# A change to a kernel

A Trainium2 kernel in raw Bass. Each change is traced through the code before it is run; then its result is given, and at the end why.

## The inputs

From the reference program:

~~~python
D_MODEL = 1024
BATCH = 1
SEQ = 512
DEPTH = 2
GRID_W = 64
CTX_LEN = 256
N_MIXERS = 4
N_PER_TYPE = tuple(len(range(m, DEPTH, N_MIXERS)) for m in range(N_MIXERS))
NORM_EPS = 1e-6
CHUNK = 64
HG_DK = 128
HG_HEADS = D_MODEL // HG_DK
HG_DV = D_MODEL // HG_HEADS
HG_WIDTH = HG_HEADS * HG_DK
AT_HD = 64
AT_HEADS = D_MODEL // AT_HD
AT_KV_HEADS = AT_HEADS // 4
AT_GROUP = AT_HEADS // AT_KV_HEADS
AT_Q_DIM = AT_HEADS * AT_HD
AT_KV_DIM = AT_KV_HEADS * AT_HD
AT_QKV_DIM = AT_Q_DIM + 2 * AT_KV_DIM
AT_WINDOW = 128
AT_BLOCK = 128
ROPE_BASE = 10000.0
AXIS_DIM = AT_HD // 2
RT_DK = 256
RT_HEADS = D_MODEL // RT_DK
RT_DV = 2 * RT_DK
RT_QK_DIM = RT_HEADS * RT_DK
RT_V_DIM = RT_HEADS * RT_DV
RT_IN_DIM = 2 * RT_QK_DIM + 2 * RT_V_DIM
RW_HEAD = 64
RW_HEADS = D_MODEL // RW_HEAD
RW_DECAY_LORA = max(32, int(round(1.8 * D_MODEL ** 0.5 / 32)) * 32)
RW_AAA_LORA = max(32, int(round(1.8 * D_MODEL ** 0.5 / 32)) * 32)
RW_GN_EPS = 64e-5
D_FF = 2816
F32 = jnp.float32
~~~

The reference program's inputs, by name, type and shape:

~~~text
x: float32 [1, 512, 1024]
c: float32 [1, 1024]
ctx: float32 [1, 256, 1024]
c_ctx: float32 [1024]
ada_w: float32 [2, 1024, 6144]
ada_b: float32 [2, 6144]
norm1_g: float32 [2, 1024]
norm2_g: float32 [2, 1024]
ffn_w_up: float32 [2, 1024, 5632]
ffn_conv_w: float32 [2, 3, 3, 2816]
ffn_conv_b: float32 [2, 2816]
ffn_w_down: float32 [2, 2816, 1024]
hg_w_in: float32 [1, 1024, 5120]
hg_lb_logits: float32 [3, 1024]
hg_norm_g: float32 [1, 128]
hg_w_out: float32 [1, 1024, 1024]
at_w_qkv: float32 [1, 1024, 1536]
at_b_qkv: float32 [1, 1536]
at_sink: float32 [1, 16]
at_w_out: float32 [1, 1024, 1024]
rt_w_in: float32 [0, 1024, 6144]
rt_decay_exp: float32 [0, 2, 4]
rt_w_out: float32 [0, 2048, 1024]
rw_mix: float32 [0, 6, 1024]
rw_w_rkv: float32 [0, 3, 1024, 1024]
rw_w0: float32 [0, 2, 1024]
rw_w1: float32 [0, 2, 1024, 64]
rw_w2: float32 [0, 2, 64, 1024]
rw_a0: float32 [0, 2, 1024]
rw_a1: float32 [0, 2, 1024, 64]
rw_a2: float32 [0, 2, 64, 1024]
rw_g1: float32 [0, 1024, 160]
rw_g2: float32 [0, 160, 1024]
rw_k_k: float32 [0, 1024]
rw_k_a: float32 [0, 1024]
rw_r_k: float32 [0, 16, 64]
rw_ln_w: float32 [0, 1024]
rw_ln_b: float32 [0, 1024]
rw_w_out: float32 [0, 1024, 1024]
final_norm_g: float32 [1024]
~~~

## The kernel

This version passes the check below. Parts that the changes do not touch are left out, as marked.

~~~python
from contextlib import ExitStack
import concourse.bass as bass
from concourse import mybir
F32 = mybir.dt.float32
F32R = mybir.dt.float32r
BF16 = mybir.dt.bfloat16
U8 = mybir.dt.uint8
ALU = mybir.AluOpType
ACT = mybir.ActivationFunctionType
AX = mybir.AxisListType
P = 128
D = 1024
KC = D // P
CTX, LAT = 256, 512
TOK = CTX + LAT
# ... lines 16 to 19 left out
GROUPS = (8, 8, 6)
HEADS = 8
GRID_H, GRID_W = LAT // 64, 64
EPS = 1e-6
LEVELS = 7
# ... lines 25 to 27 left out
assert sum(GROUPS) == FC
# ... lines 29 to 31 left out
T_HG, T_HGO = 0, 5 * HEADS
T_FF0 = T_HGO + KC + 2
FF_TILES = 2 * FC + len(GROUPS) * KC
T_AT = T_FF0 + FF_TILES
T_ATO = T_AT + 12
T_FF1 = T_ATO + KC
STEPS = T_FF1 + FF_TILES
TILES = STEPS - 2
# ... lines 40 to 46 stand in the diff
NB = 3
AHEAD = 2
ADDED = KC - 3
SH1, SC1, G1, SH2, SC2, G2 = range(6)
SMALL = {}
_at = 0
for _n, _w in (("c", 2 * KC), ("ada_b", 96), ("n1", 16), ("n2", 16), ("conv", 10 * (2 * FC + 1)),
               ("lb", 24), ("hgn", 1), ("bqkv", 12), ("sink", 16), ("fin", 8)):
    SMALL[_n] = (_at, _at + _w)
# ... lines 56 to 63 stand in the diff
        self.n = base
    def add(self, n=1):
        self.n += n
        return self
    def now(self, back=0):
        return self.n - back
# ... lines 70 to 75 left out
def trunk(nc, small_in, x_in, ada_in, w_in, ident_in, masks_in, rope_in, rot_in, tri_in, out):
    ctx = ExitStack()
    with ctx:
        def sb(name, shape, dt=F32, scope=ctx):
            return scope.enter_context(nc.sbuf_tensor(name, shape, dt))
        def sem(name):
            return ctx.enter_context(nc.semaphore(name))
        X = sb("X", [P, KC, TOK])
        with ExitStack() as s:
# ... lines 85 to 87 left out
        HH = sb("HH", [P, KC, TOK], F32R)
        HL = sb("HL", [P, KC, TOK], F32R)
        Y = sb("Y", [P, KC, TOK])
        with ExitStack() as s:
            WR = [sb(f"WR{i}", [P, KC, P], F32, s) for i in range(NB)]
        WL = [sb(f"WL{i}", [P, KC, P], F32R) for i in range(NB)]
        WH = [sb(f"WH{i}", [P, KC, P], F32R) for i in range(NB)]
# ... lines 95 to 100 stand in the diff
        ones = sb("ones", [P, 1])
        eps_t = sb("eps_t", [P, 1])
        sqrt_set = sb("sqrt_set", [P, 1])
        masks = sb("masks", [P, LEVELS + 1, P], U8)
# ... lines 105 to 109 left out
        lbt = sb("lbt", [P, 4, HEADS])
        oml = sb("oml", [P, HEADS])
        lbv = sb("lbv", [P, HEADS])
# ... lines 113 to 115 left out
        def part(name):
            a, b = SMALL[name]
            return small[:, a:b]
        c_in = part("c").rearrange("p (k v) -> p k v", v=2)
        ada_b = part("ada_b")
        norm_g = {0: part("n1").rearrange("p (l k) -> p l k", l=2), 1: part("n2").rearrange("p (l k) -> p l k", l=2)}
        conv = part("conv").rearrange("p (n t) -> p n t", t=10)
        hgn = part("hgn")
        bqkv = part("bqkv")
        fin_g = part("fin")
# ... lines 126 to 128 left out
        with ExitStack() as s:
            FD = [sb(f"FD{i}", [P, 2, TOK], F32, s) for i in range(2)]
            KK = [sb(f"KK{i}", [P, 2, TOK], F32, s) for i in range(2)]
            QQ = [sb(f"QQ{i}", [P, 2, TOK], F32, s) for i in range(2)]
            Q = sb("Q", [P, TOK], F32, s)
# ... lines 134 to 148 left out
        with ExitStack() as s:
            KH = [sb(f"KH{i}", [P, TOK], F32R, s) for i in range(2)]
            KO = [sb(f"KO{i}", [P, TOK], F32R, s) for i in range(2)]
            QH = [sb(f"QH{i}", [P, 4, LAT], F32R, s) for i in range(2)]
            QO = [sb(f"QO{i}", [P, 4, LAT], F32R, s) for i in range(2)]
# ... lines 154 to 166 left out
        SLOT = [ctx.enter_context(nc.psum_tensor(f"slot{i}", [P, 1024], F32)) for i in range(2)]
        MA = ctx.enter_context(nc.psum_tensor("MA", [P, 1024], F32))
        MB = ctx.enter_context(nc.psum_tensor("MB", [P, 1024], F32))
        LAT_SLOTS = [t[:, a:a + LAT] for t in (SLOT[0], SLOT[1], MA) for a in (0, 512)]
        NS = len(LAT_SLOTS)
        mask_stage = Y[:, 6:8, :].rearrange("p c t -> p (c t)")[:, 0:(LEVELS + 1) * P]
# ... lines 173 to 176 left out
        HEAD_STD, HEAD_RSTD = RF[0:64, 0:TOK // 2], RF[0:64, TOK // 2:TOK]
        small_in_done, rope_done = sem("small_in_done"), sem("rope_done")
        x_in_done = [sem(f"x_in_done{i}") for i in range(4)]
        ident_in_done, masks_in_done = sem("ident_in_done"), sem("masks_in_done")
        ada0_in = [sem(f"ada0_in{i}") for i in range(ADA_FIRST)]
        ada0_used = sem("ada0_used")
        w_in_done = [sem(f"w_in_done{i}") for i in range(NB)]
        piece_in = [sem(f"piece_in{i}") for i in range(4)]
        w_hi_done, w_split = sem("w_hi_done"), sem("w_split")
        tile_done = sem("tile_done")
        evacuated = [sem(f"evacuated{i}") for i in range(2)]
        slot_free = [sem(f"slot_free{i}") for i in range(NS)]
        pair_used = sem("pair_used")
        sig_ready, silu_ready, lb_shifted = sem("sig_ready"), sem("silu_ready"), sem("lb_shifted")
        ada_copied, ada_turned, ada_ready = sem("ada_copied"), sem("ada_turned"), sem("ada_ready")
        sq_ready, sq_added = sem("sq_ready"), sem("sq_added")
        ss_ready, std_ready = sem("ss_ready"), sem("std_ready")
        rstd_ready, rstd_spread = sem("rstd_ready"), sem("rstd_spread")
        normed, hi_ready, lo_ready = sem("normed"), sem("hi_ready"), sem("lo_ready")
        dve_step = sem("dve_step")
        gate_sig = sem("gate_sig")
# ... lines 198 to 204 stand in the diff
        fin_done, fin_added = sem("fin_done"), sem("fin_added")
        o_done, o_squared, o_evac, y_ready = sem("o_done"), sem("o_squared"), sem("o_evac"), sem("y_ready")
        conv_done, gelu_done, g_hi, g_lo = sem("conv_done"), sem("gelu_done"), sem("g_hi"), sem("g_lo")
        taps_ready = sem("taps_ready")
        rope_sum, rope_hi, roped = sem("rope_sum"), sem("rope_hi"), sem("roped")
        nsink_ready, edge_ready = sem("nsink_ready"), sem("edge_ready")
        at_scores, row_max, probs_ready, probs_scaled = sem("at_scores"), sem("row_max"), sem("probs_ready"), sem("probs_scaled")
        sink_col, rden_ready = sem("sink_col"), sem("rden_ready")
        p_turned, pt_ready, last_ready, pv_done, at_out = sem("p_turned"), sem("pt_ready"), sem("last_ready"), sem("pv_done"), sem("at_out")
        out_scaled, out_sent = sem("out_scaled"), sem("out_sent")
        BACK, FORE = 0, 1
        def ada_row(n):
            return row0 if n < ADA_FIRST else RB if n < ADA_FIRST + HEADS else row2
        def first_weights(q):
            part = AR0[:, :, :, :] if q == 0 else AD0[:, 4 * q - 4:4 * q, :, :]
            return part.rearrange("p a b o -> p (a b o)").rearrange("p (f n k o) -> p f n k o", f=2, n=4, k=2)
        def of_level(t, at, tokens, s):
            whole = t[:, :, :]
            return bass.AP(whole.tensor, whole.offset + at, [list(whole.ap[0]), [2 * s, tokens // (2 * s)], [TOK + s, 2], [1, s]])
        def half(t, plane, s, which):
            return t[:, plane, :].rearrange("p (n two s) -> p n two s", two=2, s=s)[:, :, which, :]
        def total(t, plane, s, which):
# ... lines 227 to 232 stand in the diff
            first = max(bi - 1, 0)
            return first, min(bi + 1, LAT // P - 1) - first + 1
        UNITS = [(i, bi, r, half) for i in range(2) for bi in range(LAT // P) for r in range(4) for half in range(2)]
        PAIRS = len(UNITS) // 2
# ... lines 237 to 239 left out
        def chunks(u):
            return 2 + window(UNITS[u][1])[1]
        def fifths(u):
            return sum(1 for j in range(0, u, 4) if chunks(j) == 5)
# ... lines 244 to 246 left out
        def pieces_after():
            after, n, t = {}, 4 * ADA_FIRST, 5
            for h in range(HEADS - 1):
# ... lines 250 to 252 left out
            t = T_FF0 + 4
            for g, chunks in enumerate(GROUPS):
# ... lines 255 to 266 left out
        def _(sp):
            sp.dma_start(small[:, :], small_in).then_inc(small_in_done, 16)
            sp.dma_start(ident[:, :], ident_in).then_inc(ident_in_done, 16)
            for i in range(4):
                sp.dma_start(X[:, 2 * i:2 * i + 2, :], x_in[:, 2 * i:2 * i + 2, :]).then_inc(x_in_done[i], 16)
            for q in range(ADA_FIRST):
                for f in range(2):
                    g = 2 * f + q // 2
                    at = (q % 2) * 256
                    for k in range(2):
                        cols = ada_in[4 * g:4 * g + 4].rearrange("n p o -> p n o")[:, :, 512 * k + at:512 * k + at + 256]
                        sp.dma_start(first_weights(q)[:, f, :, k, :], cols).then_inc(ada0_in[q], 16)
                if q == 0:
                    for t in range(2):
                        sp.dma_start(WR[t][:, :, :], w_in[t]).then_inc(w_in_done[t], 16)
            sp.dma_start(WR[2][:, :, :], w_in[2]).then_inc(w_in_done[2], 16)
            sp.dma_start(mask_stage, masks_in).then_inc(masks_in_done, 16)
            n = 4 * ADA_FIRST
            def load_piece(n):
                i = n - 4 * ADA_FIRST
                if i >= 4:
                    sp.wait_ge(pair_used, i // 2 - 1)
                sp.dma_start(AR[i % 4][:, :, :], ada_in[n].rearrange("p (f o) -> p f o", f=2)).then_inc(piece_in[i % 4], 16)
            def weights(t):
                if T_AT < t < T_AT + 6:
                    return w_in[T_AT - 2 + AT_ORDER[t - T_AT]]
                if T_FF0 < t < T_FF0 + 3:
                    return w_in[T_FF0 - 2 + (2 if t == T_FF0 + 1 else 1)]
                if t < T_HGO:
                    return w_in[t]
                if t < T_HGO + KC:
# ... lines 298 to 307 stand in the diff
                if t == T_AT + 2:
                    for s in range(2):
                        sp.wait_ge(evacuated[s], T_AT // 2)
                    sp.dma_start(rope[:, :, :], rope_in).then_inc(rope_done, 16)
                    sp.dma_start(rotm[:, :], rot_in).then_inc(rope_done, 16)
                    sp.dma_start(tri[:, :, :], tri_in).then_inc(rope_done, 16)
            for c in range(KC):
                sp.wait_ge(out_scaled, c + 1)
                sp.dma_start(out[:, c, :], Y[:, c, CTX:TOK]).then_inc(out_sent, 16)
            sp.wait_ge(out_sent, 16 * KC)
        @block.gpsimd
        def _(pool):
            def split_heads():
                for h in range(HEADS - 1):
                    pool.wait_ge(early_hi, h + 1)
                    pool.tensor_tensor(HL[:, h, :], Y[:, h, :], HH[:, h, :].bitcast(F32), ALU.subtract).then_inc(early_lo, 1)
# ... lines 324 to 333 stand in the diff
                for u in range(len(UNITS)):
                    i, bi, r, part = UNITS[u]
                    hd, n = i * 8 + part * 4 + r, chunks(u)
                    if u == 2 * LEAD:
                        pool.wait_ge(tile_done, T_AT + 12)
                    if u >= NPB:
                        pool.wait_ge(p_turned, u - NPB + 1)
                    pool.tensor_scalar(PB[u % NPB][:, n * P:n * P + 1], nsink[:, hd:hd + 1], 1.0, 0.0, ALU.mult, ALU.add).then_inc(sink_col, 1)
                    if u >= 3:
                        scaled_probs(u - 3)
                for u in range(len(UNITS) - 3, len(UNITS)):
                    scaled_probs(u)
            def scaled_probs(u):
                n = chunks(u) * P
                pool.wait_ge(rden_ready, u + 1)
# ... lines 349 to 354 stand in the diff
            turn = nc.tensor.transpose
            tile, rows, pieces, stats, sums, squares, parts = Tally(), Tally(), Tally(), Tally(), Tally(), Tally(), Tally()
            def chunk(c):
                return slice(PC0 + c * P, PC0 + (c + 1) * P)
            def begin_tile(s):
                assert tile.now() % 2 == s
                tile.add()
                pe.wait_ge(w_split, tile.now())
                if tile.some(2):
                    pe.wait_ge(evacuated[s], tile.half(2))
# ... lines 365 to 381 stand in the diff
                for k in range(kn):
                    products(s, half, k, hi, lo, kn, hg)
            def first_tiles(tokens, tokens1=None, hg=False):
                for s in range(2):
# ... lines 386 to 388 left out
                for k in range(KC):
                    pe.wait_ge(lo_ready, done + k + 1)
                    for s in range(2):
                        for half in range(2) if (tokens, tokens1 or tokens)[s] == TOK else (1,):
                            products(s, half, k, HH, HL, hg=hg)
            def full_tile(s, tokens, hi, lo, kn=KC, hg=False):
                begin_tile(s)
                if tokens == TOK and not hg:
                    for k in range(kn):
                        both_halves(s, k, hi, lo, kn)
                    return
                if tokens == TOK:
                    half_tile(s, 0, hi, lo, kn, hg)
                half_tile(s, 1, hi, lo, kn, hg)
# ... lines 403 to 414 left out
            def ada_turn():
                pe.wait_ge(ada_copied, rows.now())
                if rows.some(1):
                    pe.wait_ge(ada_ready, rows.now(1))
                turn(MB[:, 512:512 + P], ada_row(rows.now(1))[:, 0:P], ident[:, :]).then_inc(ada_turned, 1)
# ... lines 420 to 425 left out
            def ada_pair(k):
# ... lines 427 to 430 left out
                ada_products(lambda f: AR[(i + f // 2) % 4][:, f % 2, :], k).then_inc(pair_used, 1)
# ... lines 432 to 442 left out
            def ring_tile(dst, kind=None, freed=0, pair=None):
                tile.add()
                pe.wait_ge(w_split, tile.now())
                if kind is not None:
                    pe.wait_ge(evacuated[kind], T_FF0 // 2 + freed)
# ... lines 448 to 461 left out
            def square_sums(first, upto=ADDED, ring=SQ):
                sums.add(upto)
                pe.wait_ge(sq_added, sums.now())
# ... lines 465 to 481 left out
            def norm_pe(first, more=True):
                pe.wait_ge(ada_ready, rows.now())
# ... lines 484 to 508 left out
            def level_scores(b, n):
# ... lines 510 to 520 left out
                for c in range(NCH):
                    for j in range(P // w):
                        i = 1 - j if n == LEVELS - 1 else j
                        at, to = c * P + i * w, c * P + j * w
# ... lines 525 to 536 left out
            def key_value(b, n_units=0):
                pe.wait_ge(kq_final, head.now())
                pe.wait_ge(ada_ready, rows.now())
# ... lines 540 to 580 left out
            def head_step(b, parity, tail=True):
# ... lines 582 to 607 left out
                for n in range(10):
# ... lines 609 to 611 left out
                    half_tile(s, n % 2, HH, HL, hg=True)
                    between(n)
            def last_head_step(b):
                key_value(1 - b, 1)
                out_units(3)
                outputs(1 - b)
# ... lines 618 to 624 stand in the diff
                head_spread()
                out_units(6)
                pe.wait_ge(y_ready, head.now())
                head.add()
# ... lines 629 to 643 left out
            units = [(0, 0), (1, 0), (0, 1), (1, 1)] + [(0, k) for k in range(2, EARLY)] + [(1, k) for k in range(2, EARLY)]
            units += [(t, k) for t in range(2, KC) for k in range(EARLY)]
            def out_units(n):
                for _ in range(n):
                    t, k = units.pop(0)
                    if k == 0:
                        begin_tile(t % 2)
                    if t == 0:
                        pe.wait_ge(early_lo, k + 1)
# ... lines 653 to 661 stand in the diff
                    last.then_inc(tile_done, 2)
            def first_steps(k, slots=(0, 1)):
                pe.wait_ge(lo_ready, k + 1)
                for s in slots:
                    if k == 0:
                        begin_tile(s)
                    for part in range(2):
                        products(s, part, k, HH, HL, hg=True)
# ... lines 670 to 705 left out
            pe.wait_ge(early_lo, HEADS - 1)
            pe.wait_ge(w_split, T_HGO + KC + 1)
            for c in range(2):
                pe.wait_ge(evacuated[c], (T_HGO + KC) // 2)
                last_heads(c, EARLY)
            pe.wait_ge(w_split, T_FF0)
# ... lines 712 to 777 left out
            def at_turn(u):
                _, bi, r, part = UNITS[u]
# ... lines 780 to 782 left out
                for c in range(4):
                    last = turn(SLOT[0][:, 512 * part + c * P:512 * part + (c + 1) * P], PB[u % NPB][:, c * P:(c + 1) * P], ident[:, :])
                if chunks(u) == 5:
                    if u % 4 == 0 and fifths(u):
                        pe.wait_ge(last_ready, fifths(u))
                    at = (2 * (r % 2) + part) * P
                    last = turn(SLOT[1][:, at:at + P], PB[u % NPB][:, 4 * P:5 * P], ident[:, :])
                last.then_inc(p_turned, 1)
            def at_values(v, cs):
                i, bi, _, _ = UNITS[8 * v]
# ... lines 793 to 800 left out
                for c in cs:
                    for part in range(2):
                        hp = slice(64 * part, 64 * part + 64)
                        probs = PT[v % 2][part][:, c, :, :] if c < 4 else PT5[v % 2][:, :, part, :]
                        last = mm(SLOT[1][hp, 512:1024], AV[i][:, at[c], hp], probs, start=(c == 0), stop=(c == n + 1))
                if cs[-1] == n + 1:
                    last.then_inc(pv_done, 1)
# ... lines 808 to 816 stand in the diff
                for _ in range(2):
                    tile.add()
                    pe.wait_ge(w_split, tile.now())
                pe.wait_ge(row_max, len(UNITS))
# ... lines 821 to 827 left out
            def at_out_tile(t):
                tile.add()
                pe.wait_ge(w_split, tile.now())
# ... lines 831 to 865 left out
            def lat_begin():
                tile.add()
                pe.wait_ge(w_split, tile.now())
                f = lat.now()
                lat.add()
                if f >= NS:
                    pe.wait_ge(slot_free[f % NS], f // NS)
                return f, tile.now(1)
# ... lines 874 to 882 stand in the diff
                gated.add(2)
                for g, n in enumerate(GROUPS):
                    if g == 0:
                        both = [lat_begin() for _ in range(2)]
                        done = parts.now()
                        parts.add(KC)
                        for k in range(KC):
                            pe.wait_ge(lo_ready, done + k + 1)
                            for opened in both:
                                lat_products(opened, k, KC, HH, HL)
                    for _ in range(2 * n - 2 * (g == 0)):
                        opened = lat_begin()
                        for k in range(KC):
                            lat_products(opened, k, KC, HH, HL)
# ... lines 897 to 914 left out
        def _(act):
            go = nc.scalar.activation
            tile, squares, norms, stats = Tally(), Tally(), Tally(), Tally()
            his, added = Tally(), Tally()
            high = Tally()
            def split_high(last):
# ... lines 921 to 927 stand in the diff
                tile.add()
                act.wait_ge(tile_done, tile.now())
            act.wait_ge(small_in_done, 16)
            go(sig_c[:, :, :], c_in, ACT.Sigmoid).then_inc(sig_ready, 1)
            act.wait_ge(lb_shifted, 1)
            go(lbt[:, 0:3, :], lbt[:, 0:3, :], ACT.Exp).then_inc(sig_ready, 1)
            def skip_tiles(n):
                split_high(tile.now() + n - 1 + AHEAD)
# ... lines 936 to 944 left out
            def square(c, t):
                if c >= 2:
                    act.wait_ge(sq_added, added.now() + max(1, c - 2))
                go(SQ[c % 2][:, t], X[:, c, t], ACT.Square).then_inc(sq_ready, 1)
            def norm_act(tokens, shift, tiles=None, ring=None):
                t = slice(TOK - tokens, TOK)
                for c in range(KC if tiles is not None else 0):
# ... lines 952 to 958 stand in the diff
                            act.wait_ge(evacuated[c % 2], T_FF0 // 2)
                        elif ring is None:
                            act.wait_ge(evacuated[c % 2], tiles // 2 + c // 2 + 1)
                        else:
                            act.wait_ge(slot_free[(ring + c) % NS], (ring + c) // NS + 1)
                    square(c, t)
# ... lines 965 to 976 stand in the diff
                        last = go(HH[:, c, to], NT[c % 2][:, to], ACT.Identity, bias=ada[:, shift + c, v:v + 1])
                    last.then_inc(hi_ready, 1)
            def ada_copy():
                rows.add()
                act.wait_ge(pair_used, rows.times(2, -2 * ADA_FIRST))
                go(ada_row(rows.now(1))[:, 0:P], MB[:, 0:P], ACT.Copy).then_inc(ada_copied, 1)
            rows = Tally(ADA_FIRST)
            def mixer_hi(tokens, first=0):
                t = slice(TOK - tokens, TOK)
                for c in range(first, KC):
                    go(HH[:, c, t], Y[:, c, t], ACT.Copy).then_inc(hi_ready, 1)
            head = Tally()
            def decays(b, plane, s):
                next_tile()
                go(FD[b][:, plane, :], SLOT[s][:, HG0:HG1], ACT.Sigmoid)
                go(KK[b][:, 1 - plane, :], SLOT[s][:, HG0:HG1], ACT.Sigmoid, scale=-1.0).then_inc(evacuated[s], 1)
            def query(s, h):
                next_tile()
                go(Q[:, :], SLOT[s][:, HG0:HG1], ACT.Copy, scale=oml[:, h:h + 1]).then_inc(evacuated[s], 1)
            mixes, scores = Tally(), Tally()
            def mix_keys(b, n):
# ... lines 998 to 1001 left out
                if n or scores.some():
                    act.wait_ge(scores_done, scores.times(LEVELS + 1, n))
# ... lines 1004 to 1007 left out
            def values(s):
                next_tile()
                go(VT[:, :], SLOT[s][:, HG0:HG1], ACT.Copy).then_inc(evacuated[s], 1)
            def gate(s, h):
                next_tile()
                go(Y[:, h, :], SLOT[s][:, HG0:HG1], ACT.Sigmoid).then_inc(gate_sig, 1)
            def value_copy(b):
                act.wait_ge(v_turned, head.now())
                go(V[:, :], MB[:, PC0:PE0], ACT.Copy).then_inc(v_ready, 1)
            def key_copies():
                for n, (dst, src) in enumerate(((RF, MB), (RB, MA))):
                    act.wait_ge(k_turned, head.times(2, n - 1))
                    go(dst[:, :], src[:, PC0:PE0], ACT.Copy).then_inc(kt_ready, 1)
            def output_copies():
                act.wait_ge(o_done, head.now())
                go(RF[:, :], MB[:, PC0:PE0], ACT.Square).then_inc(o_squared, 1)
                go(V[:, :], MB[:, PC0:PE0], ACT.Copy, scale=hgn).then_inc(o_evac, 1)
            def head_hi(h):
                act.wait_ge(y_ready, h + 1)
                go(HH[:, h, :], Y[:, h, :], ACT.Copy).then_inc(early_hi, 1)
# ... lines 1028 to 1090 left out
            for c in range(KC):
                if c % 2 == 0:
                    act.wait_ge(x_in_done[c // 2], 16)
                if c >= 4:
                    act.wait_ge(sq_added, max(1, c - 4))
# ... lines 1096 to 1099 left out
            def row_copy(g):
                act.wait_ge(ada0_used, g + 1)
                go(ada_row(g)[:, 0:P], MB[:, 0:P], ACT.Copy).then_inc(ada_copied, 1)
# ... lines 1103 to 1132 left out
            act.wait_ge(y_ready, HEADS)
            mixer_hi(TOK, HEADS - 1)
            tile.add(KC + 2)
            def feed_forward(tokens):
                freed.add(2)
                def body(i, adds, begin=False):
                    for b in range(2):
                        u = SLOT[1] if begin and 2 * i + b in (1, 2) else SLOT[0]
                        if begin:
                            split_high(tile.now() + AHEAD)
                            tile.add()
                            act.wait_ge(tile_done, T_FF0 + U_TILES[2 * i + b] + 1)
# ... lines 1145 to 1163 left out
                        go(GH[:, i * 2 + b:i * 2 + b + 1, t0:TOK].rearrange("p o t -> p (o t)"), ACC[b][:, t0:TOK], ACT.Copy).then_inc(g_hi, 1)
# ... lines 1165 to 1173 left out
            def lat_feed_forward():
                freed.add(2)
                lat = Tally()
                def spread_out(b):
                    split_high(tile.now() + AHEAD)
                    tile.add()
                    act.wait_ge(tile_done, tile.now())
# ... lines 1181 to 1191 left out
                def gate_chunk(i, b, back):
# ... lines 1193 to 1196 left out
                    go(GH[:, i, CTX:TOK], ACC[b][:, CTX:TOK], ACT.Copy).then_inc(g_hi, 1)
# ... lines 1198 to 1214 left out
            def raw(s, j):
# ... lines 1216 to 1220 left out
                go(RAW[n % 2][:, :], SLOT[s][:, PL0:PE0], ACT.Identity, bias=bqkv[:, j:j + 1]).then_inc(evacuated[s], 1)
            def rounded(i, j):
                act.wait_ge(rope_sum, 5 * i + j + 1)
                dst = KH[i][:, CTX:TOK] if j == 0 else QH[i][:, j - 1, :]
                go(dst, RAW[(5 * i + j) % 2][:, :], ACT.Copy).then_inc(rope_hi, 1)
            def value_copy_at(i, src):
                vals.add()
                act.wait_ge(v_turned, vals.now())
                go(AV[i][:, :, :], src[:, PC0:PE0].rearrange("p (c f) -> p c f", f=P), ACT.Copy).then_inc(v_ready, 1)
            def new_values(i):
                next_tile()
                go(AVT[:, :], SLOT[1][:, PC0:PE0], ACT.Identity, bias=bqkv[:, i * 6 + 5:i * 6 + 6]).then_inc(evacuated[1], 1)
# ... lines 1233 to 1260 left out
            def early_out_hi(c):
                act.wait_ge(at_out, BLOCKS // 2)
                go(QH[0][:, c, :], Y[:, c, CTX:TOK], ACT.Copy).then_inc(hi_ready, 1)
            def at_copy(u):
                _, _, r, part = UNITS[u]
                v = u // 8
                act.wait_ge(p_turned, u + 1)
                if v >= 2 and u % 8 == 0:
                    act.wait_ge(pv_done, v - 1)
                go(PT[v % 2][part][:, :, r, :], SLOT[0][:, 512 * part:512 * part + 512].rearrange("p (c q) -> p c q", q=P), ACT.Copy).then_inc(pt_ready, 1)
            def attention():
                for k in range(PAIRS):
# ... lines 1273 to 1276 left out
                    for u in range(2 * k + 2 * LEAD, min(2 * k + 2 * LEAD + 2, len(UNITS))):
# ... lines 1278 to 1288 left out
            norm_act(LAT, None, STEPS - KC, ring=FF_TILES - KC)
        @block.vector
        def _(dve):
            tt, ts, stt, cp = nc.vector.tensor_tensor, nc.vector.tensor_scalar, nc.vector.scalar_tensor_tensor, nc.vector.tensor_copy
            tile, steps, rows, stats = Tally(), Tally(), Tally(), Tally()
            squares, added, his, spreads = Tally(), Tally(), Tally(), Tally()
            low = Tally()
            def split_low(last):
                while low.now() <= min(last, STEPS - 1):
                    t, k = low.now(), depth(low.now())
                    if t in POOL_LOWS:
                        low.add()
                        continue
# ... lines 1302 to 1308 stand in the diff
                ins.then_inc(dve_step, 1)
            def settle():
                dve.wait_ge(dve_step, steps.now())
            def link(ins):
# ... lines 1313 to 1318 left out
            lb = part("lb").rearrange("p (l h) -> p l h", l=3)
            link(tt(lbt[:, 3, :], lb[:, 0, :], lb[:, 1, :], ALU.max))
            link(tt(lbt[:, 3, :], lbt[:, 3, :], lb[:, 2, :], ALU.max))
            for n in range(3):
                last = tt(lbt[:, n, :], lb[:, n, :], lbt[:, 3, :], ALU.subtract)
# ... lines 1324 to 1326 left out
            tt(silu_w[:, :, 0:2], c_in, sig_c[:, :, :], ALU.mult).then_inc(silu_ready, 1)
            dve.wait_ge(sig_ready, 2)
            link(tt(lbt[:, 3, :], lbt[:, 0, :], lbt[:, 1, :], ALU.add))
            link(tt(lbt[:, 3, :], lbt[:, 3, :], lbt[:, 2, :], ALU.add))
            link(nc.vector.reciprocal(lbt[:, 3, :], lbt[:, 3, :]))
            link(tt(lbv[:, :], lbt[:, 0, :], lbt[:, 3, :], ALU.mult))
            link(ts(oml[:, :], lbv[:, :], -1.0, 1.0, ALU.mult, ALU.add))
            def ada_add(j):
                dve.wait_ge(ada_turned, rows.now())
                tt(ada[:, j:j + 4, :], MB[:, 512:512 + P].rearrange("p (m x) -> p m x", x=32)[:, :, 0:2],
                   ada_b[:, j:j + 4].unsqueeze(2).to_broadcast([P, 4, 2]), ALU.add).then_inc(ada_ready, 1)
            def add_square(c, tokens, upto=ADDED, ring=SQ):
# ... lines 1339 to 1342 left out
                if c > 1:
                    dve.wait_ge(sq_added, added.now())
                added.add()
                tt(SSQ[:, t], ring[0][:, t] if c == 1 else SSQ[:, t], ring[c % len(ring)][:, t], ALU.add).then_inc(sq_added, 1)
# ... lines 1347 to 1358 left out
            def second_low():
                low.add()
                dve.wait_ge(w_split, 1)
                split_low(1)
            def first_norm():
                squares.add(KC)
                def quarter(q):
                    rows.add()
                    dve.wait_ge(ada_turned, rows.now())
# ... lines 1368 to 1370 left out
                    tt(made, turned, bias.unsqueeze(3).to_broadcast([P, 2, 2, 2]), ALU.add).then_inc(ada_ready, 1)
                    dve.wait_ge(ada_ready, rows.now())
# ... lines 1373 to 1410 left out
            def norm_dve(tokens, gain, scale, shift):
                t = slice(TOK - tokens, TOK)
                squares.add(KC)
                if scale is not None:
                    dve.wait_ge(ada_ready, rows.now())
# ... lines 1416 to 1418 left out
                if scale is None:
                    for c in range(KC):
                        stt(Y[:, c, t], X[:, c, t], gain[:, c:c + 1], MB[:, PL0:PE0], ALU.mult, ALU.mult).then_inc(out_scaled, 1)
# ... lines 1422 to 1442 left out
            def mixer_lo(tokens, first=0):
                t = slice(TOK - tokens, TOK)
                for c in range(first, KC):
                    his.add()
                    dve.wait_ge(hi_ready, his.now())
                    tt(HL[:, c, t], Y[:, c, t], HH[:, c, t].bitcast(F32), ALU.subtract).then_inc(lo_ready, 1)
            def residual(tokens, gate):
                for c in range(KC):
                    split_low(tile.now() + AHEAD)
                    tile.add()
                    dve.wait_ge(tile_done, tile.now())
# ... lines 1454 to 1456 left out
            def last_residual(tokens, gate, opened=SLOT):
                for c in range(KC):
                    split_low(tile.now() + AHEAD)
                    tile.add()
                    dve.wait_ge(tile_done, tile.now())
# ... lines 1462 to 1476 left out
            def decayed_queries(b):
                mark(tt(QQ[b][:, :, :], Q[:, :].unsqueeze(1).to_broadcast([P, 2, TOK]), FD[b][:, :, :], ALU.mult))
            def diagonal(b):
                level.add()
                tt(KL[1][:, :], KK[b][:, 0, :], KK[b][:, 1, :], ALU.add).then_inc(level_ready, 1)
# ... lines 1482 to 1535 left out
            def head_out(h):
                dve.wait_ge(rstd_spread, stats.now())
                link(tt(V[:, :], V[:, :], MB[:, HG0:HG1], ALU.mult))
                y = Y[:, h:h + 1, :].rearrange("p o t -> p (o t)")
                tt(y, y, V[:, :], ALU.mult).then_inc(y_ready, 1)
            def gate(s, h):
                dve.wait_ge(gate_sig, gates.add().now())
                y = Y[:, h:h + 1, :].rearrange("p o t -> p (o t)")
                tt(y, y, SLOT[s][:, HG0:HG1], ALU.mult).then_inc(evacuated[s], 1)
            gates = Tally()
            def head_step(b, parity, h, j0, tail=True, project=True):
                forget(b, parity, h)
                first = tile.now()
                decayed_queries(b)
# ... lines 1550 to 1555 left out
                    head_rstd()
                head.add()
                take(LEVELS)
                for n in range(LEVELS):
                    merge_keys(b, n)
# ... lines 1561 to 1573 stand in the diff
                tile.add()
                dve.wait_ge(tile_done, tile.now())
                for po, to, v in spans(TOK):
                    last = stt(X[:, c, to], SLOT[c % 2][:, po], ada[:, G1 * KC + c, v:v + 1], X[:, c, to], ALU.mult, ALU.add)
# ... lines 1578 to 1586 stand in the diff
                for n in range(LEVELS):
                    merge_keys(b, n)
                    merge_queries(b, n, taken.now() + 1)
                    if n == 1:
                        early_residual(1)
# ... lines 1592 to 1599 left out
                    if n in (1, 2, 3):
                        split_low(T_HGO + 2 + n)
                    if n == 5:
                        split_low(T_HGO + 6)
                        rows.add()
                        ada_add(j0)
                early_residual(5)
                split_low(T_HGO + 7)
                states(b)
                early_residual(6)
                split_low(T_HGO + 8)
# ... lines 1611 to 1615 left out
            def final_residual():
                for c in range(KC):
                    if c < KC - 1:
                        dve.wait_ge(fin_done, c + 1)
                    else:
                        dve.wait_ge(tile_done, T_FF0)
# ... lines 1622 to 1639 left out
            j0 = 4 * ADA_FIRST
# ... lines 1641 to 1648 left out
            def feed_forward(tokens):
# ... lines 1650 to 1654 left out
                def body(i, adds, col=None, begin=False):
                    for b in range(2):
# ... lines 1657 to 1682 left out
                        dve.wait_ge(tile_done, T_FF0 + V_TILES[2 * i + b] + 1 if begin else tile.now())
                        tt(ACC[b][:, t0:TOK], ACC[b][:, t0:TOK], v[:, PE0 - tokens:PE0], ALU.mult).then_inc(evacuated[1], 1)
# ... lines 1685 to 1688 left out
                        tt(GL[:, i * 2 + b:i * 2 + b + 1, t0:TOK].rearrange("p o t -> p (o t)"), ACC[b][:, t0:TOK],
                           GH[:, i * 2 + b:i * 2 + b + 1, t0:TOK].rearrange("p o t -> p (o t)").bitcast(F32), ALU.subtract).then_inc(g_lo, 1)
# ... lines 1691 to 1704 left out
            def lat_feed_forward():
# ... lines 1706 to 1708 left out
                def gate_mult(b, back):
                    f = lat.now(1 + 2 * back)
                    dve.wait_ge(gelu_done, conv_n.now(back))
                    dve.wait_ge(tile_done, tile.now(2 * back))
                    tt(ACC[b][:, CTX:TOK], ACC[b][:, CTX:TOK], LAT_SLOTS[f % NS], ALU.mult).then_inc(slot_free[f % NS], 1)
                def gate_low(i, b, back):
                    dve.wait_ge(g_hi, conv_n.now(back))
                    tt(GL[:, i, CTX:TOK], ACC[b][:, CTX:TOK], GH[:, i, CTX:TOK].bitcast(F32), ALU.subtract).then_inc(g_lo, 1)
# ... lines 1717 to 1743 left out
                def lat_residual(last):
                    for c in range(KC):
# ... lines 1746 to 1749 left out
                        dve.wait_ge(tile_done, tile.now())
                        stt(X[:, c, CTX:TOK], LAT_SLOTS[f % NS], ada[:, 48 + G2 * KC + c, 0:1], X[:, c, CTX:TOK],
                            ALU.mult, ALU.add).then_inc(slot_free[f % NS], 1)
# ... lines 1753 to 1766 left out
            ts(nsink[:, :], part("sink"), -1.0, None, ALU.mult).then_inc(nsink_ready, 1)
# ... lines 1768 to 1777 left out
            def rope_sums(n):
# ... lines 1779 to 1786 left out
                tt(RAW[b][:, :], RAW[b][:, :], ROT[:, :], ALU.add).then_inc(rope_sum, 1)
            def rope_low(n):
                i, j = n // 5, n % 5
                hi, lo = (KH[i][:, CTX:TOK], KO[i][:, CTX:TOK]) if j == 0 else (QH[i][:, j - 1, :], QO[i][:, j - 1, :])
                dve.wait_ge(rope_hi, n + 1)
                tt(lo, RAW[n % 2][:, :], hi.bitcast(F32), ALU.subtract).then_inc(roped, 1)
# ... lines 1793 to 1818 left out
            def masked_max(u):
                i, bi, r, part = UNITS[u]
                hd, n = i * 8 + part * 4 + r, chunks(u)
                dve.wait_ge(at_scores, u + 1 + (u + 1) % 2)
                if u >= NPB:
                    dve.wait_ge(p_turned, u - NPB + 1)
# ... lines 1825 to 1833 left out
            def early_out_lo(c):
                his.add()
                dve.wait_ge(hi_ready, his.now())
                tt(QO[0][:, c, :], Y[:, c, CTX:TOK], QH[0][:, c, :].bitcast(F32), ALU.subtract).then_inc(lo_ready, 1)
            def fifth_copy(u):
                v, r = u // 8, UNITS[u][2]
                dve.wait_ge(p_turned, u + 1)
                if v >= 2:
                    dve.wait_ge(pv_done, v - 1)
                cp(PT5[v % 2][:, r - 1:r + 1, :, :], SLOT[1][:, 0:512].rearrange("p (r h q) -> p r h q", r=2, h=2)).then_inc(last_ready, 1)
            def at_evac(v):
                i, bi, _, _ = UNITS[8 * v]
                dve.wait_ge(pv_done, v + 1)
                cp(Y[:, i * 4:i * 4 + 4, CTX + bi * P:CTX + (bi + 1) * P], SLOT[1][:, 512:1024].rearrange("p (r q) -> p r q", q=P)).then_inc(at_out, 1)
# ... lines 1848 to 1868 left out
def kernel(**inputs):
# ... lines 1870 to 1877 left out
    def tiles(w):
# ... lines 1879 to 1952 left out
~~~

## The check

Each version is built for the chip and then run in the instruction-level simulator with its race detector on. The run must end, and the outputs must be finite and agree with the reference within bounds. A version can fail by a data race, a semaphore race, a deadlock, NaN or inf, wrong values, a read of memory that it has not written, or a refusal by the build. The simulator fills memory that was never written with NaN and refuses most reads of bytes that still belong to an earlier tile.

## Change 1, to the kernel above

~~~diff
--- before.py
+++ after.py
@@ -40,7 +40,8 @@
 EARLY = HEADS - 2
 EARLY_OUT = (20, 22, 24, 26)
 AT_ORDER = (0, 5, 1, 2, 3, 4)
-POOL_LOWS = (T_FF0 + 1, T_FF0 + 2)
+ASIDE = {T_FF0 - 2: 0, T_FF0 - 1: 1, T_AT + 2: 1, T_FF1 + 2: 1}
+POOL_LOWS = (T_FF0 + 1, T_FF0 + 2, T_AT + 2, T_FF1 + 2)
 U_TILES, V_TILES = (0, 1, 4, 6), (2, 3, 5, 7)
 ADA_GROUPS = 24
 ADA_FIRST = 4
@@ -56,8 +57,6 @@
     _at += _w
 NSMALL = _at
 def depth(t):
-    if T_AT - KC <= t < T_AT or t >= STEPS - KC:
-        return GROUPS[-1]
     return EARLY if T_HGO <= t < T_HGO + KC else KC
 class Tally:
     def __init__(self, base=0):
@@ -95,6 +94,11 @@
         with ExitStack() as s:
             rope = sb("rope", [P, 2, LAT], F32, s)
             PB = [sb(f"PB{i}", [P, 5 * P + 1], F32, s) for i in range(3, 7)] + PB
+        with ExitStack() as s:
+            XR = [sb(f"XR{i}", [P, KC, P], F32, s) for i in range(2)]
+        with ExitStack() as s:
+            XL = [sb(f"XL{i}", [P, KC, P], F32R, s) for i in range(2)]
+            XH = [sb(f"XH{i}", [P, KC, P], F32R, s) for i in range(2)]
         AR0 = sb("ada_raw", [P, 4, 2, 512])
         AR = [AR0[:, i, :, :] for i in range(4)]
         ident = sb("ident", [P, P])
@@ -198,7 +202,6 @@
         level_ready, scores_done, scores_read = sem("level_ready"), sem("scores_done"), sem("scores_read")
         keys_ready, keys_mixed = sem("keys_ready"), sem("keys_mixed")
         v_turned, v_ready = sem("v_turned"), sem("v_ready")
-        queries_ready = sem("queries_ready")
         kq_final, k_turned, kt_ready = sem("kq_final"), sem("k_turned"), sem("kt_ready")
         kv_done, states_ready = sem("kv_done"), sem("states_ready")
         early_hi, early_lo = sem("early_hi"), sem("early_lo")
@@ -227,6 +230,12 @@
             return half(t, plane, s, which)[:, :, 0:1]
         def spread_totals(t, plane, s, which):
             return total(t, plane, s, which).to_broadcast([P, TOK // (2 * s), s])
+        def loaded(t):
+            return XR[ASIDE[t]] if t in ASIDE else WR[t % NB]
+        def high_of(t):
+            return XH[ASIDE[t]] if t in ASIDE else WH[t % NB]
+        def low_of(t):
+            return XL[ASIDE[t]] if t in ASIDE else WL[t % NB]
         def padded(u):
             return u[:, 0:UW].rearrange("p (h w) -> p h w", w=GRID_W + 2), u[:, UW:]
         def window(bi):
@@ -298,10 +307,17 @@
                     return w_in[t, :, 0:EARLY, :]
                 if t < T_FF0:
                     return w_in[T_HGO:T_HGO + KC, :, t - KC - T_HGO + EARLY, :].rearrange("n p o -> p n o")
-                return w_in[t - 2, :, 0:depth(t), :]
+                return w_in[t - 2]
             for t in range(NB, STEPS):
-                sp.wait_ge(tile_done, t - NB + 1)
-                sp.dma_start(WR[t % NB][:, 0:depth(t), :], weights(t)).then_inc(w_in_done[t % NB], 16)
+                if t == T_FF0 - 2:
+                    sp.wait_ge(pair_used, 2 * HEADS)
+                elif t == T_AT + 2:
+                    sp.wait_ge(pair_used, 2 * (ADA_GROUPS - ADA_FIRST))
+                elif t == T_FF1 + 2:
+                    sp.wait_ge(p_turned, len(UNITS))
+                elif t not in ASIDE:
+                    sp.wait_ge(tile_done, t - (2 * NB if t - NB in ASIDE else NB) + 1)
+                sp.dma_start(loaded(t)[:, 0:depth(t), :], weights(t)).then_inc(w_in_done[t % NB], 16)
                 for _ in range(PIECES.get(t, 0)):
                     load_piece(n)
                     n += 1
@@ -324,10 +340,11 @@
             def weights_low(t):
                 pool.wait_ge(w_hi_done, t + 1)
                 pool.wait_ge(w_split, t)
-                pool.tensor_tensor(WL[t % NB][:, :, :], WR[t % NB][:, :, :], WH[t % NB][:, :, :].bitcast(F32), ALU.subtract).then_inc(w_split, 1)
+                pool.tensor_tensor(low_of(t)[:, :, :], loaded(t)[:, :, :], high_of(t)[:, :, :].bitcast(F32), ALU.subtract).then_inc(w_split, 1)
             weights_low(0)
             split_heads()
-            for t in POOL_LOWS:
+            pool.wait_ge(sq_added, KC - 2 + ADDED)
+            for t in POOL_LOWS[:3]:
                 weights_low(t)
             def sink_columns():
                 pool.wait_ge(nsink_ready, 1)
@@ -349,6 +366,7 @@
                 pool.tensor_scalar(PB[u % NPB][:, 0:n], PB[u % NPB][:, 0:n], rden[u % 4][:, :], 1.0, ALU.mult, ALU.mult).then_inc(probs_scaled, 1)
             pool.wait_ge(tile_done, T_AT + 7)
             sink_columns()
+            weights_low(T_FF1 + 2)
         @block.tensor
         def _(pe):
             mm = nc.tensor.matmul
@@ -365,17 +383,17 @@
             def products(s, half, k, hi, lo, kn=KC, hg=False):
                 po, to = HG_HALVES[half] if hg else spans(TOK)[half][:2]
                 w = tile.now(1) if (tile.now(1)) % 2 == s else tile.now(2)
-                mm(SLOT[s][:, po], WH[w % NB][:, k, :], hi[:, k, to], start=(k == 0), stop=False)
-                mm(SLOT[s][:, po], WH[w % NB][:, k, :], lo[:, k, to], start=False, stop=False)
-                last = mm(SLOT[s][:, po], WL[w % NB][:, k, :], hi[:, k, to], start=False, stop=(k == kn - 1))
+                mm(SLOT[s][:, po], high_of(w)[:, k, :], hi[:, k, to], start=(k == 0), stop=False)
+                mm(SLOT[s][:, po], high_of(w)[:, k, :], lo[:, k, to], start=False, stop=False)
+                last = mm(SLOT[s][:, po], low_of(w)[:, k, :], hi[:, k, to], start=False, stop=(k == kn - 1))
                 if half == 1 and k == kn - 1:
                     last.then_inc(tile_done, 1)
             def both_halves(s, k, hi, lo, kn=KC, dst=None):
                 dst = SLOT[s] if dst is None else dst
                 w = tile.now(1) if (tile.now(1)) % 2 == s else tile.now(2)
-                for part, (wt, x) in enumerate(((WH, hi), (WH, lo), (WL, hi))):
+                for part, (wt, x) in enumerate(((high_of, hi), (high_of, lo), (low_of, hi))):
                     for po, to, _ in spans(TOK):
-                        last = mm(dst[:, po], wt[w % NB][:, k, :], x[:, k, to], start=(k == 0 and part == 0), stop=(k == kn - 1 and part == 2))
+                        last = mm(dst[:, po], wt(w)[:, k, :], x[:, k, to], start=(k == 0 and part == 0), stop=(k == kn - 1 and part == 2))
                 if k == kn - 1:
                     last.then_inc(tile_done, 1)
             def half_tile(s, half, hi, lo, kn=KC, hg=False):
@@ -618,7 +636,6 @@
                 level_scores(b, -1)
                 out_units(2)
                 head_sums()
-                pe.wait_ge(queries_ready, 1)
                 level_scores(b, 0)
                 out_units(7)
                 level_scores(b, 1)
@@ -653,9 +670,9 @@
                     both_halves(t % 2, k, HH, HL, EARLY)
             def last_heads(c, k):
                 w = T_HGO + KC + k - EARLY
-                for part, (wt, x) in enumerate(((WH, HH), (WH, HL), (WL, HH))):
+                for part, (wt, x) in enumerate(((high_of, HH), (high_of, HL), (low_of, HH))):
                     for po, to, _ in spans(TOK):
-                        last = mm(SLOT[c % 2][:, po], wt[w % NB][:, c, :], x[:, k, to], start=(k == EARLY and part == 0), stop=(k == HEADS - 1 and part == 2))
+                        last = mm(SLOT[c % 2][:, po], wt(w)[:, c, :], x[:, k, to], start=(k == EARLY and part == 0), stop=(k == HEADS - 1 and part == 2))
                 if k == HEADS - 1 and c < KC - 1:
                     last.then_inc(fin_done, 1)
                 elif k == HEADS - 1:
@@ -808,9 +825,9 @@
             def at_out_products(t, k):
                 w, dst = T_ATO + t, (MA, MB, SLOT[0], SLOT[1])[t if t < 2 else 2 + t % 2][:, PL0:PE0]
                 hi, lo = (QH[0][:, k, :], QO[0][:, k, :]) if k < 4 else (HH[:, k, CTX:TOK], HL[:, k, CTX:TOK])
-                mm(dst, WH[w % NB][:, k, :], hi, start=(k == 0), stop=False)
-                mm(dst, WH[w % NB][:, k, :], lo, start=False, stop=False)
-                last = mm(dst, WL[w % NB][:, k, :], hi, start=False, stop=(k == KC - 1))
+                mm(dst, high_of(w)[:, k, :], hi, start=(k == 0), stop=False)
+                mm(dst, high_of(w)[:, k, :], lo, start=False, stop=False)
+                last = mm(dst, low_of(w)[:, k, :], hi, start=False, stop=(k == KC - 1))
                 if k == KC - 1:
                     last.then_inc(tile_done, 1)
             def at_out_begin():
@@ -874,9 +891,9 @@
             def lat_products(opened, k, kn, hi, lo):
                 f, w = opened
                 dst, t = LAT_SLOTS[f % NS], slice(CTX, TOK)
-                mm(dst, WH[w % NB][:, k, :], hi[:, k, t], start=(k == 0), stop=False)
-                mm(dst, WH[w % NB][:, k, :], lo[:, k, t], start=False, stop=False)
-                last = mm(dst, WL[w % NB][:, k, :], hi[:, k, t], start=False, stop=(k == kn - 1))
+                mm(dst, high_of(w)[:, k, :], hi[:, k, t], start=(k == 0), stop=False)
+                mm(dst, high_of(w)[:, k, :], lo[:, k, t], start=False, stop=False)
+                last = mm(dst, low_of(w)[:, k, :], hi[:, k, t], start=False, stop=(k == kn - 1))
                 if k == kn - 1:
                     last.then_inc(tile_done, 1)
             def lat_feed_forward():
@@ -921,7 +938,7 @@
                 while high.now() <= min(last, STEPS - 1):
                     t = high.now()
                     act.wait_ge(w_in_done[t % NB], 16 * (t // NB + 1))
-                    go(WH[t % NB][:, 0:depth(t), :], WR[t % NB][:, 0:depth(t), :], ACT.Copy).then_inc(w_hi_done, 1)
+                    go(high_of(t)[:, 0:depth(t), :], loaded(t)[:, 0:depth(t), :], ACT.Copy).then_inc(w_hi_done, 1)
                     high.add()
             def next_tile():
                 split_high(tile.now() + AHEAD)
@@ -952,7 +969,7 @@
                     if c == 1:
                         go(sqrt_set[:, :], eps_t[:, :], ACT.Sqrt)
                     if tiles is not None:
-                        split_high(T_FF0 if tiles == T_HGO else tiles + c + AHEAD)
+                        split_high(T_FF0 + min(2, max(0, c - 3)) if tiles == T_HGO else tiles + c + AHEAD)
                         if tiles == T_HGO and c < KC - 2:
                             act.wait_ge(fin_added, c + 1)
                         elif tiles == T_HGO:
@@ -965,12 +982,11 @@
                 added.add(ADDED)
                 token_std(1.0 / D, (TOK - tokens) // P)
                 if tiles == T_HGO:
-                    split_high(T_FF0 + 1)
+                    split_high(T_FF0 + 2)
                 if shift is None:
                     return
+                split_high(tile.now() + AHEAD)
                 for c in range(KC):
-                    if c == 2:
-                        split_high(tile.now() + AHEAD)
                     norms.add()
                     act.wait_ge(normed, norms.now())
                     for _, to, v in spans(tokens):
@@ -1302,7 +1318,7 @@
                     dve.wait_ge(w_hi_done, t + 1)
                     if t - 1 in POOL_LOWS:
                         dve.wait_ge(w_split, t)
-                    tt(WL[t % NB][:, 0:k, :], WR[t % NB][:, 0:k, :], WH[t % NB][:, 0:k, :].bitcast(F32), ALU.subtract).then_inc(w_split, 1)
+                    tt(low_of(t)[:, 0:k, :], loaded(t)[:, 0:k, :], high_of(t)[:, 0:k, :].bitcast(F32), ALU.subtract).then_inc(w_split, 1)
                     low.add()
             def mark(ins):
                 steps.add()
@@ -1561,13 +1577,12 @@
                     if tail and n == 0:
                         head_out(h - 1)
                     merge_queries(b, n, taken.now() + 1)
-                    if n == LEVELS - 1:
-                        rows.add()
-                        ada_add(j0)
                     take(n)
                     merge_totals(b, n)
                     if project and n in (0, 2, 3, 4):
                         split_low(first + (3 if n == 0 else n + 2))
+                rows.add()
+                ada_add(j0)
                 if project:
                     gate(parity, h + 1)
             def early_residual(c):
@@ -1578,9 +1593,9 @@
                 last.then_inc(evacuated[c % 2], 1)
             def last_head_step(b, j0):
                 forget(b, 0, 7)
+                decayed_queries(b)
                 states(1 - b)
                 diagonal(b)
-                tt(QQ[b][:, :, :], Q[:, :].unsqueeze(1).to_broadcast([P, 2, TOK]), FD[b][:, :, :], ALU.mult).then_inc(queries_ready, 1)
                 head.add()
                 take(LEVELS)
                 split_low(T_HGO + 2)
~~~

### Trace

1. Hunks in order.
- Constants: `ASIDE` and a longer `POOL_LOWS`. With T_HGO=40, T_FF0=50, T_AT=118, T_ATO=130, T_FF1=138 and STEPS=206, `ASIDE` is {48:0, 49:1, 120:1, 140:1} and `POOL_LOWS` is (51, 52, 120, 140).
- `depth`: tail tiles load all 8 chunks.
- Buffers: XR, XL, XH in scoped stacks ahead of AR0.
- `queries_ready` removed, helpers `loaded`, `high_of`, `low_of` added.
- SP: new waits and destinations, still on `w_in_done[t % NB]`.
- Pool: lows of 120 and 140, a `sq_added` wait.
- PE: operands through the helpers, one wait removed.
- ACT: split points move.
- DVE: low through the helpers, `ada_add` moved, `decayed_queries` moved.

2. Where do the new buffers lie? The stack before them frees `rope` and four PB tiles, so XR, XL/XH and AR0 all start at rope's base. XR0 and XL0 take bytes 0–4K, XR1 and XL1 4–8K, XH0 8–12K, XH1 12–16K, and AR0 is 4*2*512*4 = 16K. XL is thus XR in place, elementwise, as WL lies on WR. Nothing grows beyond AR0.

3. Are AR's bytes free for 48 and 49? `sp.wait_ge(pair_used, 2 * HEADS)` is 16 pairs, that is 32 pieces, the eight groups that `ada_row` sends to RB. The next pieces come in the second section, which starts at `t = T_FF0 + 4`. If the first is at 54, SP has waited `tile_done` ≥ 54-3+1 = 52, so tiles 48 and 49 are consumed. The exact `PIECES` keys are left out.

4. Bytes for 120: `pair_used` ≥ 2*20 = 40 means every piece is consumed. Rope then lands in bytes 0–4K, disjoint from slot 1. PB's first sink column waits `tile_done` ≥ 125, after tile 120. Bytes for 140: UNITS has 2*4*4*2 = 64 entries, and `p_turned` ≥ 64 follows every transpose of PB, the last reader. Closed by those two waits.

5. Bytes of the ordinary ring. t=50: `tile_done` ≥ 48, slot 2 last held 47. t=51: 48 is aside, so 51-6+1 = 46, and slot 0 last held 45. t=52: 47, slot 1 last held 46. t=53: 51, slot 2 held 50. t=123: 118, slot 0 last held 117. t=143: 138, slot 2 last held 137. All data overwrites are guarded.

6. Does the shared load semaphore keep one DMA in flight? Before, load t waited for tile t-3 to be done, so load t-3 had landed and been read. ACT waits `act.wait_ge(w_in_done[t % NB], 16 * (t // NB + 1))`. The aside loads drop the old wait yet keep `.then_inc(w_in_done[t % NB], 16)`. The Trainium skill's DMA page warns that a later DMA's early engine completions can fill the count of an earlier one on the same semaphore, and that completion is not in issue order for one issuing engine.

7. Pair 117 and 120, both on `w_in_done[0]`. SP issues 117 after `tile_done` ≥ 115, 118 after 116, 119 after 117 (tile 116 done), then 120 after `pair_used` ≥ 40. Does tile 116 being done imply that load 117 landed? Tile 116 needs `w_split` ≥ 117, that is lows 0..116. In `last_residual`, DVE does `split_low(tile.now() + AHEAD)` before each evacuation: evacuating 114 needs low 116, while low 117 comes before evacuating 115, which tile 117 needs. ACT's hi of 117 in `norm_act` is at c=5 and gates nothing for tile 116. So nothing printed orders the landing of 117 before the issue of 120. ACT's wait for 117 is 16*40 = 640, which increments of 120 could help to reach while part of 117 is outstanding. `pair_used` counts ada matmuls and says nothing of weight loads, unless the fortieth pair happens to lie later in PE's queue; that placement is left out.

8. Pair 45 and 48, also semaphore 0. 47 is issued at `tile_done` ≥ 45, so tile 44 is done, which needs low 44 and the evacuation of 42. `last_head_step` does low 45 at n == 3. 48 then needs only `pair_used` ≥ 16. Whether the sixteenth pair follows hi 45 is left out.

9. Pair 48 and 51. SP issues 50 on `tile_done` ≥ 48, then 51 on 46, already met. Tile 47 done needs evacuation of 45, which is `early_residual(5)`, and low 48 comes only after `early_residual(6)`. The printed waits do not place load 48's landing before the issue of 51. The same holds for 49 and 52.

10. Pair 120 and 123. ACT now does `split_high(tile.now() + AHEAD)` ahead of the norm's chunk loop, so hi 120 precedes every `hi_ready` of that norm. PE's tile 118 needs `lo_ready`, and SP's 121 waits `tile_done` ≥ 119, so 120 has landed before 123. 140 and 143 close likewise: hi 140 precedes tile 138's operands. Pair 137 and 140: 139 is issued on tile 136 done, `p_turned` is older, and tile 137's own completion is not awaited, as in step 7.

11. Pool: low 120 waits `w_hi_done` ≥ 121 and `w_split` ≥ 120; DVE skips 120 and waits `w_split` ≥ 121 for 121, since 120 is in `POOL_LOWS`. 140 comes after `sink_columns`, and DVE's 141 waits likewise. The Pool operands are SBUF fp32 and float32r, legal. No cycle appears: 140's load waits PE's probability transposes, which use tiles loaded before it.

12. Removed `queries_ready`: QQ's write moves before `states` and `diagonal`, using the marked form of `head_step`. PE's `level_scores(b, 0)` then rests on `level_ready`, raised by `diagonal` behind QQ's write; the waits in `level_scores` are left out, so this is unproved but follows the same helper. The moved `ada_add` still precedes the next `key_value`, which waits `ada_ready`, and PE's final scores do not need it in the printed lines.

13. Weighing. Byte reuse, counts, legality and the Pool ordering close. What stays open is the aside load's increment on a semaphore whose previous load in that residue may still be in flight: 45/48, 48/51, 49/52, 117/120, 137/140. A race detector should report that as a wait which different increments can meet, and it would come first around tiles 45 to 52. Wrong data would be only a consequence. The forecast is a semaphore race, with doubt left by the hidden placements of the ada pairs and ACT's splits.

Verdict before the run: it fails with a semaphore race (chance of passing: 33 in 100).

### Result

The version failed with a semaphore race.

~~~text
SemaphoreRace: SP (I-230) increments semaphore 114:w_in_done1 from 256 to 272 and is not ordered after Activation (I-13704)'s wait for it >= 256, which can be met by SP (I-225) (incremented it to 256) and also by this update: on hardware the wait may pass after either.
~~~

## Trying a fix

Step 6 names the fault, though its list of pairs omits this one: 256 is 16 * (46 // 3 + 1), the wait for load 46, and 272 is load 49's count on `w_in_done1`. Aside loads need semaphores of their own, with ring counts that skip them; this mends every pair.

~~~diff
--- before.py
+++ after.py
@@ -187,4 +187,5 @@
         w_in_done = [sem(f"w_in_done{i}") for i in range(NB)]
         piece_in = [sem(f"piece_in{i}") for i in range(4)]
+        aside_in = {t: sem(f"aside_in{t}") for t in ASIDE}
         w_hi_done, w_split = sem("w_hi_done"), sem("w_split")
         tile_done = sem("tile_done")
@@ -237,4 +238,8 @@
         def low_of(t):
             return XL[ASIDE[t]] if t in ASIDE else WL[t % NB]
+        def arrival(t):
+            if t in ASIDE:
+                return aside_in[t], 16
+            return w_in_done[t % NB], 16 * len([u for u in range(t % NB, t + 1, NB) if u not in ASIDE])
         def padded(u):
             return u[:, 0:UW].rearrange("p (h w) -> p h w", w=GRID_W + 2), u[:, UW:]
@@ -318,5 +323,5 @@
                 elif t not in ASIDE:
                     sp.wait_ge(tile_done, t - (2 * NB if t - NB in ASIDE else NB) + 1)
-                sp.dma_start(loaded(t)[:, 0:depth(t), :], weights(t)).then_inc(w_in_done[t % NB], 16)
+                sp.dma_start(loaded(t)[:, 0:depth(t), :], weights(t)).then_inc(arrival(t)[0], 16)
                 for _ in range(PIECES.get(t, 0)):
                     load_piece(n)
@@ -938,5 +943,5 @@
                 while high.now() <= min(last, STEPS - 1):
                     t = high.now()
-                    act.wait_ge(w_in_done[t % NB], 16 * (t // NB + 1))
+                    act.wait_ge(*arrival(t))
                     go(high_of(t)[:, 0:depth(t), :], loaded(t)[:, 0:depth(t), :], ACT.Copy).then_inc(w_hi_done, 1)
                     high.add()
~~~

Each aside load now has a semaphore raised once. A ring load such as 51 follows 45 on its semaphore, and its `tile_done` wait of 46 orders it after ACT's wait for 45; 52, 123 and 143 behave alike. ACT's ring counts skip the aside loads, so they can be met. Four more semaphores should fit. The risk is a second fault in left-out parts: the piece schedule over the same bytes, or the moved query product. Chance of passing: 80 in 100.

The patched version passed the check.

The run confirms that aside loads on semaphores of their own, with matching ring counts, clear the race, and no second fault followed; the patched version was not run on a chip. The patch cures the fault. No wait is added, so the early loads, the XR buffers and the Pool lows all stay, at the price of four semaphores. No run tested 48, 120 or 140 alone. The piece schedule and the moved query product rest on left-out lines and were not tested alone. The list of pairs that omits 46/49 stands in step 13 of the trace, not in step 6 as the try says.

## Why change 1 failed

The rule that decides the case is the one for a wait for at least a count: a further increment is safe when it is ordered after the wait, or after the increments that the wait counted. Load 49 was ordered after neither. It matches no branch of SP's waits, since `elif t not in ASIDE` skips it, and merely follows 48 in issue.

Before the change, `sp.wait_ge(tile_done, t - NB + 1)` held it until tile 46 was done. Own bytes made that wait needless for the data, but not for the counter.

The trace in hindsight. The forecast was right, by the right mechanism, decided in step 6. The reported pair, 46 and 49, was never examined. Step 13's "What stays open" names "45/48, 48/51, 49/52, 117/120, 137/140" and leaves out 46/49, which is the plainest case because load 49 has no wait of its own.

The result settles 46/49 only. The other named pairs remain unproved in the failing version. The patched version puts each of those pairs on separate semaphores.

Steps 3, 7 and 8 rested on left-out `PIECES` keys or pair placements, and step 12 on left-out lines. The passing run supports step 12's moves in the simulator.

To carry over. When some loads of a ring move to their own buffers and lose the ring's wait, check whether they still increment the ring's semaphore. List every residue pair, including loads that match no wait branch. Where they do share it, each later increment must be ordered after the earlier wait or after the increments that the wait counted; otherwise the load needs its own semaphore.
